# A change to a kernel

A Trainium2 kernel in Tile. Each change is traced through the code before it is run; then its result is given, and at the end why.

## The reference

~~~python
import numpy as np
def setup_inputs():
    batch, seq_len, d_model = (16, 2048, 256)
    return {'w': np.random.randn(d_model).astype(np.float32) * 0.1, 'u': np.random.randn(d_model).astype(np.float32), 'k': np.random.randn(batch, seq_len, d_model).astype(np.float32), 'v': np.random.randn(batch, seq_len, d_model).astype(np.float32)}
def reference(w: np.ndarray, u: np.ndarray, k: np.ndarray, v: np.ndarray) -> np.ndarray:
    batch, seq_len, d_model = k.shape
    output = np.zeros_like(v)
    for b in range(batch):
        aa = np.zeros(d_model, dtype=np.float32)
        bb = np.zeros(d_model, dtype=np.float32)
        pp = np.full(d_model, -1e+38, dtype=np.float32)
        for t in range(seq_len):
            kk = k[b, t, :].copy()
            vv = v[b, t, :].copy()
            ww = u + kk
            qq = np.maximum(pp, ww)
            e1 = np.exp(pp - qq)
            e2 = np.exp(ww - qq)
            output[b, t, :] = (e1 * aa + e2 * vv) / (e1 * bb + e2 + 1e-08)
            ww = pp - w + kk
            qq = np.maximum(ww, kk)
            e1 = np.exp(ww - qq)
            e2 = np.exp(kk - qq)
            aa = e1 * aa + e2 * vv
            bb = e1 * bb + e2
            pp = qq
    return output.astype(np.float32)
import numpy as _np_drawn
_drawn = setup_inputs
def setup_inputs():
    _np_drawn.random.seed(64133007)
    return _drawn()
~~~

## The kernel

This version passes the check below.

~~~python
from contextlib import ExitStack
import concourse.bass as bass
import concourse.tile as tile
from concourse import bass_utils, mybir
from concourse._compat import with_exitstack
F32 = mybir.dt.float32
F32R = mybir.dt.float32r
BF16 = mybir.dt.bfloat16
ALU = mybir.AluOpType
ACT = mybir.ActivationFunctionType
@with_exitstack
def kernel_body(
    ctx: ExitStack,
    tc: tile.TileContext,
    w: bass.AP,
    u: bass.AP,
    k: bass.AP,
    v: bass.AP,
    out: bass.AP,
):
    nc = tc.nc
    K = tc.keep_in_program_order
    PE, DVE, SC, POOL, SP = nc.tensor, nc.vector, nc.scalar, nc.gpsimd, nc.sync
    B, T, Dm = k.shape
    HS = 64
    TC = 2 * HS
    NST = T // TC
    D = 2 * Dm
    NP = 4 * NST
    RING = 12
    AHEAD = 6
    LAG = 9
    RS = 2.0 ** -20
    CAP = 54.0
    consts = ctx.enter_context(tc.tile_pool(name="consts", bufs=1))
    kpool = ctx.enter_context(tc.tile_pool(name="kpool", bufs=AHEAD))
    vpool = ctx.enter_context(tc.tile_pool(name="vpool", bufs=6))
    vbpool = ctx.enter_context(tc.tile_pool(name="vbpool", bufs=4))
    rpool = ctx.enter_context(tc.tile_pool(name="rpool", bufs=2))
    opool = ctx.enter_context(tc.tile_pool(name="opool", bufs=3))
    small = ctx.enter_context(tc.tile_pool(name="small", bufs=2))
    tiny = ctx.enter_context(tc.tile_pool(name="tiny", bufs=1))
    ps = ctx.enter_context(tc.tile_pool(name="ps", bufs=1, space=bass.MemoryType.PSUM))
    kr_of, vr_of, VB = {}, {}, {}
    def v_mode(n):
        return "dma" if n >= 9 and n % 4 == 2 else "dve"
    def load(n, kq=None, vq=None):
        c, p = divmod(n, 4)
        src = [x[4 * p:4 * p + 4, c * TC:(c + 1) * TC, :].rearrange("n t d -> t n d") for x in (k, v)]
        kr = kpool.tile([128, 4, Dm], F32, tag="kr", name="kr")
        K((kq or POOL).dma_start(out=kr, in_=src[0]))
        kr_of[n] = kr
        if v_mode(n) == "dma":
            vb = vbpool.tile([128, 4, Dm], BF16, tag="vb", name="vb")
            K(POOL.dma_start(out=vb, in_=src[1]))
            VB[n] = vb
        else:
            vr = vpool.tile([128, 4, Dm], F32, tag="vr", name="vr")
            K((vq or POOL).dma_start(out=vr, in_=src[1]))
            vr_of[n] = vr
    def matrix(name, dt):
        return consts.tile([128, 128], dt, tag=name, name=name)
    def fill(ap, value):
        K(DVE.memset(ap.bitcast(F32) if ap.dtype == F32R else ap, value))
    GE, NE = ALU.is_ge, ALU.not_equal
    def select(ap, cmp, fill, base, cm, pattern):
        K(POOL.affine_select(out=ap, in_=ap, pattern=pattern, compare_op=cmp,
                             fill=fill, base=base, channel_multiplier=cm))
    M1, I1, Lx, COf = [matrix(x, F32) for x in ("M1", "I1", "Lx", "COf")]
    wuf = consts.tile([128, 2, Dm], F32, tag="wuf", name="wuf")
    idle = consts.tile([128, D], BF16, tag="idle", name="idle")
    OH = consts.tile([128, 56], BF16, tag="OH", name="OH")
    Sel = consts.tile([128, 3, 2, 2, 4, 2], F32, tag="Sel", name="Sel")
    fill(M1, -1.0)
    fill(wuf, 0.0)
    load(0, SP, SP)
    for r, g0, x in ((0, 0, w), (1, 2, u)):
        K(SC.dma_start(out=wuf.rearrange("(g r) n d -> r g n d", r=32)[r, g0:4], in_=bass.AP(
            tensor=x.tensor, offset=x.offset, ap=[[0, 4 - g0], [0, 2], list(x.ap[0])])))
    K(SC.preload_act_table_set("natural_log_exp_and_others"))
    fill(I1, 0.0)
    fill(idle, 0.0)
    fill(Lx, 1.0)
    select(M1, GE, 0.0, -1, -1, [[1, 128]])
    select(I1, NE, 1.0, 0, -1, [[1, 128]])
    for q in range(2):
        K(POOL.iota(COf[64 * q:64 * q + 64, :], pattern=[[0, 2], [1, HS]], base=-HS // 2 - q, channel_multiplier=0,
                    allow_small_or_imprecise_dtypes=True))
    for g in (2, 3):
        select(COf, NE, 1.0, -32 * g - 1, 1, [[0, 128]])
    select(Lx, GE, 0.0, -1, -1, [[1, 128]])
    for h in range(2):
        select(Lx, NE, 1.0, -(HS * h + HS - 1), 1, [[0, 128]])
    for n in range(1, 3):
        load(n)
    NLE, NLZ, CO = matrix("NLE", F32R), matrix("NLZ", F32R), matrix("CO", F32R)
    K(DVE.tensor_scalar(NLE, M1, 0.5, None, ALU.add))
    for h in range(2):
        fill(NLE[HS * h:HS * h + HS, HS * (1 - h):HS * (2 - h)], 0.0)
    K(DVE.tensor_tensor(NLZ, NLE, I1, ALU.add))
    fill(Sel, 0.0)
    for j, r in ((0, 64), (1, 0), (2, 8)):
        for h in range(2):
            select(Sel[:, j, h], NE, 1.0, -r - h, 1, [[-16, 2], [-2, 4], [-32, 2]])
    for n in range(3, AHEAD):
        load(n)
    fill(OH, 0.0)
    for h in range(2):
        fill(OH[HS * h:HS * h + HS, 24 + h:25 + h], 1.0)
        fill(OH[HS * h:HS * h + 1, 32 + h:33 + h], 1.0)
    K(DVE.tensor_copy(CO, COf))
    for h in range(2):
        fill(Lx[HS * h:HS * h + HS, HS * (1 - h):HS * (2 - h)], 0.0)
    mats = {}
    for name, x, f in (("Id", I1, 1.0), ("IdN", I1, RS), ("L", Lx, 1.0), ("LN", Lx, RS)):
        mats[name] = matrix(name, BF16)
        K(DVE.tensor_single_scalar(mats[name], x, f, op=ALU.mult))
    mats["OH"], mats["Sel"] = OH, Sel.rearrange("p a h n c i -> p (a h) n (c i)")
    WU = consts.tile([128, D], F32R, tag="WU", name="WU")
    K(DVE.tensor_copy(WU, wuf.rearrange("p n d -> p (n d)")))
    EZR = consts.tile([128, 4, RING, 2, D], BF16, tag="EZR", name="EZR")
    KM = {}
    PS = ps.tile([128, 8, D], F32, tag="PS", name="PS")
    DENB, NUMB, MISC = PS[:, 4:6, :], PS[:, 6, :], PS[:, 7, :]
    TURNS = 9
    def half(n, z):
        j = (2 * n + z) % 3 if n < TURNS else z
        return PS[:, 2 * j:2 * j + 2, :]
    def ez(n):
        return EZR[:, :, n % RING]
    def round_k(n):
        km = consts.tile([128, 4, Dm], F32R, tag=f"km{n % 2}", name="km") if n < 2 else KM[n - 2]
        K(DVE.tensor_copy(km, kr_of.pop(n)))
        KM[n] = km
    def logs(n):
        km = KM[n].rearrange("p (i n) d -> p i (n d)", i=2)
        def rows(q):
            for i in range(2):
                g = 32 * (2 * q + i)
                K(PE.matmul(half(n, q)[:, i, :], CO[g:g + 32, :], WU[g:g + 32, :], start=True, stop=False,
                            tile_position=(g, 0), skip_group_check=True))
        def steps(q):
            for i in range(2):
                K(PE.matmul(half(n, q)[:, i, :], (NLE, NLZ)[q], km[:, i, :], start=False, stop=True,
                            skip_group_check=True))
        rows(0)
        rows(1)
        steps(0)
        steps(1)
    def exps(n):
        if n < TURNS:
            for q in range(2):
                K(SC.activation(ez(n)[:, q], half(n, q), ACT.Exp))
        else:
            K(SC.activation(ez(n)[:, 0:2], PS[:, 0:4, :].rearrange("p (q i) x -> p q i x", q=2), ACT.Exp))
    def cast_v(n):
        mode = v_mode(n)
        if mode == "dma":
            return
        vb = vbpool.tile([128, 4, Dm], BF16, tag="vb", name="vb")
        vr = vr_of.pop(n)
        if mode == "act":
            K(SC.activation(vb, vr, ACT.Copy))
        elif mode == "pool":
            K(POOL.tensor_copy(vb, vr))
        else:
            K(DVE.tensor_copy(vb, vr))
        VB[n] = vb
    def times_v(n):
        vb = VB.pop(n).rearrange("p (i n) d -> p i (n d)", i=2)
        K(DVE.tensor_mul(ez(n)[:, 2:4], ez(n)[:, 0:2], vb.unsqueeze(1).broadcast_to([128, 2, 2, D])))
    st = {}
    LL = consts.tile([128, 2, 2 * NST + 2, 32], F32, tag="LL", name="LL")
    A_of = [consts.tile([128, 8, 32], F32, tag=f"A{j}", name=f"A{j}") for j in range(2)]
    AB_of = [consts.tile([128, 2, 2, 32], F32, tag=f"AB{j}", name=f"AB{j}") for j in range(2)]
    CB_of = [consts.tile([128, 4, 128], BF16, tag=f"CB{j}", name=f"CB{j}") for j in range(2)]
    def state_start():
        for t in CB_of:
            K(DVE.memset(t, 0.0))
        K(DVE.memset(LL[:, 1, 1:2, :], 0.0))
        K(DVE.memset(A_of[1][:, 5:6, :], 100.0))
        K(DVE.memset(AB_of[0][:, :, 0, :], 0.0))
    def sums(n):
        c, p = divmod(n, 4)
        t = MISC[:, 0:Dm]
        for o in range(2):
            x = 24 - 16 * o - 2 * p
            for j in range(4):
                q, i = divmod(j, 2)
                K(PE.matmul(t[32 * j:32 * j + 32, :], mats["OH"][:, x:x + 32],
                            ez(n)[:, 2 * q, i, Dm * o:Dm * o + Dm],
                            start=p == 0 and o == 0, stop=p == 3 and o == 1,
                            tile_position=(0, 32 * j), skip_group_check=True))
    def copy_sums(c):
        ts = tiny.tile([128, Dm], F32, tag="ts", name="ts")
        if c == NST - 1:
            K(DVE.tensor_copy(ts, MISC[:, 0:Dm]))
        else:
            K(SC.activation(ts, MISC[:, 0:Dm], ACT.Copy))
        st[c, "ts"] = ts
    def turn(c):
        TS = MISC[:, Dm:Dm + 192].rearrange("p (a n e m) -> p a n e m", a=6, n=2, e=2)
        ts = st.pop((c, "ts"))
        for e in range(2):
            K(PE.matmul(TS[:, :, :, e, :], ts[:, 128 * e:128 * e + 128], mats["Sel"], start=True, stop=True,
                        skip_group_check=True))
        st[c, "TS"] = TS.rearrange("p a n e m -> p a (n e m)")
    def state_logs(c):
        K(SC.activation(LL[:, :, 2 * c + 2:2 * c + 4, :],
                        st[c, "TS"][:, 2:6, :].rearrange("p (a h) x -> p a h x", a=2), ACT.Ln))
    def state_offsets(c):
        A, last = A_of[c % 2], A_of[(c + 1) % 2]
        nF = tiny.tile([128, 2, 32], F32, tag="nF", name="nF")
        K(DVE.scalar_tensor_tensor(nF, LL[:, 1, 2 * c + 1:2 * c + 3, :], -1.0, LL[:, 1, 2 * c + 2:2 * c + 4, :],
                                   ALU.mult, ALU.subtract))
        for h in range(2):
            K(DVE.tensor_add(A[:, 6 + h, :], last[:, 5, :] if h == 0 else A[:, 4, :], nF[:, h, :]))
            K(DVE.scalar_tensor_tensor(A[:, 4 + h, :], LL[:, 0, 2 * c + 2 + h, :], -1.0, A[:, 6 + h, :],
                                       ALU.mult, ALU.min))
        K(DVE.tensor_sub(A[:, 0:2, :], A[:, 4:6, :], A[:, 6:8, :]))
        K(DVE.tensor_scalar(A[:, 2:4, :], A[:, 6:8, :], -1.0, CAP, ALU.mult, ALU.min))
    def state_weights(c):
        G = tiny.tile([128, 6, 32], F32, tag="G", name="G")
        K(SC.activation(G, A_of[c % 2][:, 0:6, :], ACT.Exp))
        st[c, "G"] = G
    def state_chain(c):
        G, TS = st[c, "G"], st.pop((c, "TS"))
        AB = AB_of[c % 2]
        tb = tiny.tile([128, 2, 2, 32], F32, tag="tb", name="tb")
        x = tiny.tile([128, 2, 32], F32, tag="x", name="x")
        K(DVE.tensor_mul(x, AB[:, :, 0, :], G[:, 0, :].unsqueeze(1).broadcast_to([128, 2, 32])))
        K(DVE.tensor_mul(tb, TS[:, 0:4, :].rearrange("p (a h) x -> p a h x", a=2),
                         G[:, 4:6, :].unsqueeze(1).broadcast_to([128, 2, 2, 32])))
        K(DVE.tensor_add(AB[:, :, 1, :], x, tb[:, :, 0, :]))
        CB = CB_of[c % 2]
        K(DVE.tensor_mul(bass.AP(tensor=CB.tensor, offset=CB.offset, ap=[list(CB.ap[0]), [64, 2], [32, 2], [129, 4], [4, 8]]),
                         AB.rearrange("p a h (b m) -> p a h b m", b=4),
                         G[:, 2:4, :].rearrange("p h (b m) -> p h b m", b=4).unsqueeze(1).broadcast_to([128, 2, 2, 4, 8])))
        st[c, "tb"] = tb
    def state_next(c):
        G, tb = st.pop((c, "G")), st.pop((c, "tb"))
        AB, nxt = AB_of[c % 2], AB_of[(c + 1) % 2]
        y = tiny.tile([128, 2, 32], F32, tag="y", name="y")
        K(DVE.tensor_mul(y, AB[:, :, 1, :], G[:, 1, :].unsqueeze(1).broadcast_to([128, 2, 32])))
        K(DVE.tensor_add(nxt[:, :, 0, :], y, tb[:, :, 1, :]))
    def turn_back(c):
        t = MISC[:, Dm:Dm + 128]
        for b in range(4):
            K(PE.matmul(t, CB_of[c % 2][:, b, :], mats["Id"], start=b == 0 and c == NST - 1, stop=b == 3,
                        skip_group_check=True))
        st[c, "CT"] = t
    def inject(c):
        cb = small.tile([128, 128], BF16, tag="cb", name="cb")
        K(DVE.tensor_copy(cb, st.pop((c, "CT"))))
        r0 = 4 * c % RING
        for q in range(2):
            for h in range(2):
                r, x = HS * h + HS - 1, 32 * (2 * q + h)
                K(SP.dma_start(
                    out=EZR[r:r + 1, 2 * (1 - q), r0:r0 + 4, :, :].rearrange("o p i (b x) -> o (p i b) x", b=4),
                    in_=cb[x:x + 32, :]))
    RD, OT = {}, {}
    def den(n):
        for m, q in (("L", 0), ("Id", 1)):
            for i in range(2):
                K(PE.matmul(DENB[:, i, :], mats[m], ez(n)[:, q, i, :], start=q == 0, stop=q == 1,
                            skip_group_check=True))
    def recip(n, between=lambda: None):
        rd = rpool.tile([128, 2, D], F32, tag="rd", name="rd")
        for i in (slice(0, 1), slice(1, 2)) if n == NP - 1 else (slice(0, 2),):
            K(SC.activation(rd[:, i, :], DENB[:, i, :], ACT.Ln, scale=RS))
            between()
            K(SC.activation(rd[:, i, :], rd[:, i, :], ACT.Exp, scale=-1.0))
        RD[n] = rd
    def num(n, bank, i):
        for m, q in (("LN", 2), ("IdN", 3)):
            K(PE.matmul(bank, mats[m], ez(n)[:, q, i, :], start=q == 2, stop=q == 3, skip_group_check=True))
    def mult(n, bank, i):
        if n not in OT:
            OT[n] = opool.tile([128, 4, Dm], F32, tag="ot", name="ot")
        o, rd = OT[n].rearrange("p (i n) d -> p i (n d)", i=2), RD[n]
        K(DVE.tensor_mul(o[:, i, :], bank, rd[:, i, :]))
    def store(n):
        c, p = divmod(n, 4)
        RD.pop(n)
        K(POOL.dma_start(out=out[4 * p:4 * p + 4, c * TC:(c + 1) * TC, :].rearrange("n t d -> t n d"),
                         in_=OT.pop(n)))
    def last_outputs(n, H):
        c, p = divmod(n, 4)
        for i in range(2):
            mult(n, H[:, i, :], i)
            for j, eng in ((0, SP), (1, SC)):
                b = 4 * p + 2 * i + j
                K(eng.dma_start(out=out[b, c * TC:(c + 1) * TC, :], in_=OT[n][:, 2 * i + j, :]))
    later = {}
    for c in range(NST):
        s = 4 * c + 3
        plan = [(s + 1, "act", copy_sums), (s + 1, "pe", turn),
                (s + 2, "act", state_logs), (s + 2, "chain", state_offsets),
                (s + 3, "act", state_weights), (s + 3, "chain", state_chain),
                (s + 4, "nums", turn_back), (s + 4, "mid", inject), (s + 4, "chain", state_next)]
        if c == NST - 1:
            plan = [(s, "last", copy_sums), (s + 1, "nums", turn),
                    (s + 1, "recip", state_logs), (s + 1, "mid", state_offsets),
                    (s + 2, "recip", state_weights), (s + 2, "mid", state_chain),
                    (s + 2, "pe", turn_back), (s + 2, "last", inject)]
        for slot, where, f in plan:
            later.setdefault((slot, where), []).append((f, c))
    def small_work(n, where):
        for f, c in later.pop((n, where), []):
            f(c)
    for _ in range(14):
        K(PE.matmul(MISC, idle[:, 0:128], idle, start=True, stop=True, skip_group_check=True))
    round_k(0)
    logs(0)
    cast_v(0)
    round_k(1)
    state_start()
    for n in range(NP + LAG + 2):
        q, qp = n - LAG, n - LAG - 1
        live, out_q, out_qp = n < NP, 0 <= q < NP, 0 <= qp < NP
        if n + AHEAD < NP:
            load(n + AHEAD)
        drain = n > NP
        if drain and out_qp:
            H = PS[:, 2 * (n % 2):2 * (n % 2) + 2, :]
            for i in range(2):
                num(qp, H[:, i, :], i)
        elif out_qp:
            num(qp, NUMB, 0)
        if q > 0 and out_q:
            den(q)
        if 0 < n < NP:
            sums(n - 1)
        small_work(n, "nums")
        if live:
            exps(n)
        small_work(n, "act")
        if q > 0 and out_q:
            recip(q, lambda: small_work(n, "recip"))
        if qp == NP - 1:
            last_outputs(qp, H)
        elif drain and out_qp:
            small_work(n, "mid")
            mult(qp, H, slice(0, 2))
            store(qp)
        elif out_qp:
            mult(qp, NUMB, 0)
        small_work(n, "mid")
        if n + 2 < NP:
            round_k(n + 2)
        if n + 1 < NP:
            cast_v(n + 1)
        if out_qp and not drain:
            num(qp, NUMB, 1)
            mult(qp, NUMB, 1)
            store(qp)
        small_work(n, "chain")
        if live:
            times_v(n)
        if n + 1 < NP:
            logs(n + 1)
        if q == 0:
            den(q)
            recip(q)
        if n == NP - 1:
            sums(n)
        small_work(n, "pe")
        small_work(n, "last")
    assert not later
_INS = ['w', 'u', 'k', 'v']
_OUTS = [((16, 2048, 256), 'float32')]
def kernel(**inputs):
    import numpy as _np
    import concourse.bacc as _bacc
    import concourse.tile as _tile
    from concourse import mybir as _mybir
    from concourse.bass_utils import run_bass_kernel_spmd as _run
    nc = _bacc.Bacc("TRN2", target_bir_lowering=False, num_devices=1)
    arrays, args = {}, []
    for name in _INS:
        a = _np.ascontiguousarray(inputs[name])
        if a.dtype.kind in "iu":
            a = a.astype(_np.int64)
        arrays[f"in_{name}_dram"] = a
        args.append(nc.dram_tensor(f"in_{name}_dram", a.shape, _mybir.dt.from_np(a.dtype), kind="ExternalInput").ap())
    for i, (shape, dtype) in enumerate(_OUTS):
        dt = _mybir.dt.from_np(_np.dtype(dtype))
        args.append(nc.dram_tensor(f"out_{i}_dram", shape, dt, kind="ExternalOutput").ap())
    with _tile.TileContext(nc) as tc:
        kernel_body(tc, *args)
    r = _run(nc, [arrays], core_ids=[0])
    got = tuple(r.results[0][f"out_{i}_dram"] for i in range(len(_OUTS)))
    return got[0]
~~~

## The check

Each version is built for the chip and then run in the instruction-level simulator with its race detector on. The run must end, and the outputs must be finite and agree with the reference within bounds. A version can fail by a data race, a semaphore race, a deadlock, NaN or inf, wrong values, a read of memory that it has not written, or a refusal by the build. The simulator fills memory that was never written with NaN and refuses most reads of bytes that still belong to an earlier tile. Tile gives a tile its slot at its first write; tiles of one tag take their slots in the order in which the code first writes them, while other ready work may be reordered; a deadlock over slots is found when the kernel is built.

## Change 1, to the kernel above

~~~diff
--- before.py
+++ after.py
@@ -68,12 +68,14 @@
                              fill=fill, base=base, channel_multiplier=cm))
     M1, I1, Lx, COf = [matrix(x, F32) for x in ("M1", "I1", "Lx", "COf")]
     wuf = consts.tile([128, 2, Dm], F32, tag="wuf", name="wuf")
-    idle = consts.tile([128, D], BF16, tag="idle", name="idle")
+    CB_of = [consts.tile([128, 4, 128], BF16, tag=f"CB{j}", name=f"CB{j}") for j in range(2)]
+    idle = CB_of[1].rearrange("p b x -> p (b x)")
     OH = consts.tile([128, 56], BF16, tag="OH", name="OH")
     Sel = consts.tile([128, 3, 2, 2, 4, 2], F32, tag="Sel", name="Sel")
     fill(M1, -1.0)
     fill(wuf, 0.0)
-    load(0, SP, SP)
+    for n in range(3):
+        load(n, SP, SP)
     for r, g0, x in ((0, 0, w), (1, 2, u)):
         K(SC.dma_start(out=wuf.rearrange("(g r) n d -> r g n d", r=32)[r, g0:4], in_=bass.AP(
             tensor=x.tensor, offset=x.offset, ap=[[0, 4 - g0], [0, 2], list(x.ap[0])])))
@@ -91,7 +93,7 @@
     select(Lx, GE, 0.0, -1, -1, [[1, 128]])
     for h in range(2):
         select(Lx, NE, 1.0, -(HS * h + HS - 1), 1, [[0, 128]])
-    for n in range(1, 3):
+    for n in range(3, AHEAD):
         load(n)
     NLE, NLZ, CO = matrix("NLE", F32R), matrix("NLZ", F32R), matrix("CO", F32R)
     K(DVE.tensor_scalar(NLE, M1, 0.5, None, ALU.add))
@@ -99,11 +101,9 @@
         fill(NLE[HS * h:HS * h + HS, HS * (1 - h):HS * (2 - h)], 0.0)
     K(DVE.tensor_tensor(NLZ, NLE, I1, ALU.add))
     fill(Sel, 0.0)
-    for j, r in ((0, 64), (1, 0), (2, 8)):
+    for j, r in ((0, 0), (1, 8), (2, 64)):
         for h in range(2):
             select(Sel[:, j, h], NE, 1.0, -r - h, 1, [[-16, 2], [-2, 4], [-32, 2]])
-    for n in range(3, AHEAD):
-        load(n)
     fill(OH, 0.0)
     for h in range(2):
         fill(OH[HS * h:HS * h + HS, 24 + h:25 + h], 1.0)
@@ -173,10 +173,8 @@
     LL = consts.tile([128, 2, 2 * NST + 2, 32], F32, tag="LL", name="LL")
     A_of = [consts.tile([128, 8, 32], F32, tag=f"A{j}", name=f"A{j}") for j in range(2)]
     AB_of = [consts.tile([128, 2, 2, 32], F32, tag=f"AB{j}", name=f"AB{j}") for j in range(2)]
-    CB_of = [consts.tile([128, 4, 128], BF16, tag=f"CB{j}", name=f"CB{j}") for j in range(2)]
     def state_start():
-        for t in CB_of:
-            K(DVE.memset(t, 0.0))
+        fill(CB_of[0], 0.0)
         K(DVE.memset(LL[:, 1, 1:2, :], 0.0))
         K(DVE.memset(A_of[1][:, 5:6, :], 100.0))
         K(DVE.memset(AB_of[0][:, :, 0, :], 0.0))
@@ -207,7 +205,7 @@
         st[c, "TS"] = TS.rearrange("p a n e m -> p a (n e m)")
     def state_logs(c):
         K(SC.activation(LL[:, :, 2 * c + 2:2 * c + 4, :],
-                        st[c, "TS"][:, 2:6, :].rearrange("p (a h) x -> p a h x", a=2), ACT.Ln))
+                        st[c, "TS"][:, 0:4, :].rearrange("p (a h) x -> p a h x", a=2), ACT.Ln))
     def state_offsets(c):
         A, last = A_of[c % 2], A_of[(c + 1) % 2]
         nF = tiny.tile([128, 2, 32], F32, tag="nF", name="nF")
@@ -229,7 +227,7 @@
         tb = tiny.tile([128, 2, 2, 32], F32, tag="tb", name="tb")
         x = tiny.tile([128, 2, 32], F32, tag="x", name="x")
         K(DVE.tensor_mul(x, AB[:, :, 0, :], G[:, 0, :].unsqueeze(1).broadcast_to([128, 2, 32])))
-        K(DVE.tensor_mul(tb, TS[:, 0:4, :].rearrange("p (a h) x -> p a h x", a=2),
+        K(DVE.tensor_mul(tb, TS.rearrange("p (a h) x -> p a h x", a=3)[:, 0:3:2],
                          G[:, 4:6, :].unsqueeze(1).broadcast_to([128, 2, 2, 32])))
         K(DVE.tensor_add(AB[:, :, 1, :], x, tb[:, :, 0, :]))
         CB = CB_of[c % 2]
@@ -254,11 +252,9 @@
         K(DVE.tensor_copy(cb, st.pop((c, "CT"))))
         r0 = 4 * c % RING
         for q in range(2):
-            for h in range(2):
-                r, x = HS * h + HS - 1, 32 * (2 * q + h)
-                K(SP.dma_start(
-                    out=EZR[r:r + 1, 2 * (1 - q), r0:r0 + 4, :, :].rearrange("o p i (b x) -> o (p i b) x", b=4),
-                    in_=cb[x:x + 32, :]))
+            K(SP.dma_start(
+                out=EZR[HS - 1:128:HS, 2 * q, r0:r0 + 4, :, :].rearrange("h p i (b x) -> h (p i b) x", b=4),
+                in_=cb[HS * q:HS * q + HS, :].rearrange("(h m) x -> h m x", h=2)))
     RD, OT = {}, {}
     def den(n):
         for m, q in (("L", 0), ("Id", 1)):
@@ -300,7 +296,7 @@
                 (s + 3, "act", state_weights), (s + 3, "chain", state_chain),
                 (s + 4, "nums", turn_back), (s + 4, "mid", inject), (s + 4, "chain", state_next)]
         if c == NST - 1:
-            plan = [(s, "last", copy_sums), (s + 1, "nums", turn),
+            plan = [(s + 1, "copy", copy_sums), (s + 1, "turn", turn),
                     (s + 1, "recip", state_logs), (s + 1, "mid", state_offsets),
                     (s + 2, "recip", state_weights), (s + 2, "mid", state_chain),
                     (s + 2, "pe", turn_back), (s + 2, "last", inject)]
@@ -309,62 +305,87 @@
     def small_work(n, where):
         for f, c in later.pop((n, where), []):
             f(c)
-    for _ in range(14):
-        K(PE.matmul(MISC, idle[:, 0:128], idle, start=True, stop=True, skip_group_check=True))
+    def idle_matmuls(n, bank):
+        for _ in range(n):
+            K(PE.matmul(bank, idle[:, 0:128], idle, start=True, stop=True, skip_group_check=True))
+    idle_matmuls(16, MISC)
     round_k(0)
     logs(0)
     cast_v(0)
     round_k(1)
     state_start()
-    for n in range(NP + LAG + 2):
+    for n in range(LAG):
+        load(n + AHEAD)
+        exps(n)
+        small_work(n, "act")
+        logs(n + 1)
+        if n:
+            sums(n - 1)
+        small_work(n, "nums")
+        small_work(n, "pe")
+        idle_matmuls(4, NUMB)
+        small_work(n, "mid")
+        small_work(n, "chain")
+        times_v(n)
+        cast_v(n + 1)
+        round_k(n + 2)
+    for n in range(LAG, NP):
         q, qp = n - LAG, n - LAG - 1
-        live, out_q, out_qp = n < NP, 0 <= q < NP, 0 <= qp < NP
         if n + AHEAD < NP:
             load(n + AHEAD)
-        drain = n > NP
-        if drain and out_qp:
-            H = PS[:, 2 * (n % 2):2 * (n % 2) + 2, :]
-            for i in range(2):
-                num(qp, H[:, i, :], i)
-        elif out_qp:
+        first = n == LAG
+        if not first:
             num(qp, NUMB, 0)
-        if q > 0 and out_q:
             den(q)
-        if 0 < n < NP:
+        if n % 4 == 0:
             sums(n - 1)
         small_work(n, "nums")
-        if live:
-            exps(n)
+        exps(n)
         small_work(n, "act")
-        if q > 0 and out_q:
-            recip(q, lambda: small_work(n, "recip"))
-        if qp == NP - 1:
-            last_outputs(qp, H)
-        elif drain and out_qp:
-            small_work(n, "mid")
-            mult(qp, H, slice(0, 2))
-            store(qp)
-        elif out_qp:
+        if not first:
+            recip(q)
             mult(qp, NUMB, 0)
         small_work(n, "mid")
         if n + 2 < NP:
             round_k(n + 2)
         if n + 1 < NP:
             cast_v(n + 1)
-        if out_qp and not drain:
+        else:
+            times_v(n)
+        if not first:
             num(qp, NUMB, 1)
             mult(qp, NUMB, 1)
             store(qp)
         small_work(n, "chain")
-        if live:
+        if n + 1 < NP:
             times_v(n)
-        if n + 1 < NP:
             logs(n + 1)
-        if q == 0:
+        else:
+            den(q + 1)
+        if first:
             den(q)
             recip(q)
-        if n == NP - 1:
-            sums(n)
+        if n % 4:
+            sums(n - 1)
+        small_work(n, "pe")
+    sums(NP - 1)
+    small_work(NP, "copy")
+    for n in range(NP, NP + LAG + 1):
+        q, qp = n - LAG, n - LAG - 1
+        H = PS[:, 2 * (n % 2):2 * (n % 2) + 2, :]
+        for i in range(2):
+            num(qp, H[:, i, :], i)
+        small_work(n, "turn")
+        if q < NP:
+            recip(q, lambda: small_work(n, "recip"))
+        if q + 1 < NP:
+            den(q + 1)
+        if qp == NP - 1:
+            last_outputs(qp, H)
+        else:
+            mult(qp, H, slice(0, 2))
+            store(qp)
+        small_work(n, "mid")
         small_work(n, "pe")
         small_work(n, "last")
     assert not later
~~~

### Trace

1. Hunks, in order.
 - `idle` becomes a view of `CB_of[1]`, which is now allocated early.
 - `load(0..2)` go to SP, `load(3..5)` to POOL.
 - `Sel` rows are reordered to (0, 8, 64).
 - `state_start` fills only `CB_of[0]`.
 - `state_logs` reads `TS[:, 0:4]`; `state_chain` takes `TS` blocks 0 and 2.
 - `inject` becomes two DMAs, each covering both halves h, into `EZR` partitions 63 and 127.
 - The last chunk's plan uses the new places "copy" and "turn".
 - The single loop is split into a warm-up (n = 0..8), a main loop (9..63) and a drain (64..73). The calls to `sums`, `logs`, `den`, `times_v` and `cast_v` move.

2. `idle` aliasing. `CB_of[1]` is [128, 4, 128] bf16, so the view is [128, 512], equal to `D`. `fill(idle, 0.0)` zeroes it once, and `fill(CB_of[0], 0.0)` covers the other. The question is whether an idle matmul reads weights after `state_chain(1)` has written `CB_of[1]`. That chain runs at slot s+3 = 10, and the idle matmuls end at n = 8; c = 0 writes `CB_of[0]` at slot 6. The operand is zero throughout. The write touches only the columns of step 4 offset by b, so the zeros elsewhere persist as `turn_back` needs.

3. `Sel` against its readers. `sums` puts group 0 on partitions 0..63 and group 2 (times v) on 64..127. Within 32 rows, `OH` places full sums at 2p+h (+16 for o = 1) and first-row values at 8+2p+h. The new `TS` blocks are 0 = sums, 1 = first rows, 2 = v sums. `state_logs` takes blocks 0 and 1, filling `LL[:, 0]` and `LL[:, 1]` as before. `rearrange(... a=3)[:, 0:3:2]` gives sums, then v sums, so `AB` now has the denominator at a = 0. `inject` sends `cb[0:64]` to group 0 and `cb[64:128]` to group 2. The swap is consistent.

4. `inject` access patterns. The destination starts at partition 63 with step 64; its leading dimension alone carries partitions, the form already used for `wuf` with step 32. The source `cb[...].rearrange("(h m) x -> h m x", h=2)` has m, a later dimension, stepping one partition. The Trainium skill's DMA page states that an SBUF-side pattern whose non-leading dim steps whole partitions mis-addresses on the chip. Here h and m are a plain split, with steps 32 rows and 1 row, and would merge into one dimension of 64 rows; whether the builder merges them is not in the printed lines. It remains a possible fault, first met at slot 7.

5. Load slots. `kpool` has 6 buffers; `load(6)` at n = 0 reuses the slot of `kr` 0, read by `round_k(0)` before the loop. `vr` 0 is read by `cast_v(0)`, also before it. For n < 9, `times_v(n)` now precedes `cast_v(n+1)`, which only frees `vb` slots sooner. No new cycle appears.

6. Warm-up order. Each trip runs `exps(n)`, `small_work(n, "act")`, `logs(n + 1)`, `if n: sums(n - 1)`, then "nums", "pe", "mid", "chain". The question is whether the work at "act" reads something that `sums` still has to write.
 - For c = 0, s = 3, so the unchanged plan entry `(s + 1, "act", copy_sums)` runs at slot 4.
 - Trips: n = 1 issues `sums(0)`, n = 2 `sums(1)`, n = 3 `sums(2)`.
 - At n = 4, `copy_sums(0)` is written first and `sums(3)` after it.
 
 The removed loop had `if 0 < n < NP: sums(n - 1)` ahead of "act". The main loop keeps this for n = 12, 16, ... through `if n % 4 == 0: sums(n - 1)` before `exps`. The warm-up has no such line.

7. What `copy_sums(0)` then reads. Tile orders the copy against the matmuls in traced order, so the copy into `ts` precedes `sums(3)` and sees only p = 0, 1, 2. `sums(0)` wrote all 32 rows of each j with start, and `OH` is zero in the columns that land on rows of p = 3. Rows 6, 7, 14, 15, 22, 23, 30, 31 of each group of 32 are therefore written, and hold exact zeros. There is no read of unwritten memory. `sums(3)` adds its rows later into `MISC`, but `ts` is already taken, and `sums(4)` restarts the bank with `start=p == 0 and o == 0`.

8. Following the zeros. `turn(0)` at slot 4 "pe" multiplies `ts` by `Sel`; for c index 3 (p = 3) the selected rows are zero, so those `TS` columns are exactly 0 in every block. At slot 5 `state_logs(0)` applies `ACT.Ln` to `TS[:, 0:4]`, giving Ln(0) = -inf in `LL[:, 0]` and `LL[:, 1]`.
 In `state_offsets(0)`:
 - `nF[0]` = -0 - (-inf) = +inf.
 - `A[:, 6]` = 100 + inf = +inf.
 - `A[:, 4]` = min(+inf, +inf) = +inf.
 - `A[:, 0] = A[:, 4] - A[:, 6]` = inf - inf = NaN.
 
 `state_weights` takes `Exp` of it, and `G[:, 0]` is NaN. It multiplies `AB`, passes `CB`, and `turn_back` spreads NaN across the sum, since 0 times NaN is NaN in a matmul. `inject` then puts it into `EZR`.

9. Same place for c = 1: s = 7, `copy_sums(1)` at slot 8 before `sums(7)`. This repeats the loss. From c = 2 (slot 12) the main loop orders it correctly, but `LL` and `A` carry the bad values on.

10. Remaining places. The last chunk: `sums(NP - 1)`, then `small_work(NP, "copy")` and "turn" at n = 64; "recip" and "mid" at 64 and 65, "pe" and "last" at 65 are all called, so `assert not later` holds. In the drain, `recip(q)` precedes `den(q + 1)`, and `den(55)` at n = 63 supplies the first `recip(55)` at n = 64. `num(qp)` into the `PS` halves alternates with n. `times_v(63)` in the else branch of n = 63 precedes its consumer `sums(63)`.

11. Weighing. The misplaced `copy_sums` is certain on every schedule, because dependencies follow the written order. It meets its first effect at slot 5, ahead of the `inject` source pattern at slot 7, which depends on an unseen builder step. The logarithm of an exact zero is expected to produce -inf and then NaN for the batches of p = 3, so the forecast is non-finite values.

Verdict before the run: it produces NaN or inf (chance of passing: 4 in 100).

### Result

The version produced NaN or inf.

~~~text
NonfiniteError: dt.float32@PS_187_set+3840:[[4096, 128], [1, 128]]_acted has 4096 nonfinite elements, 25%
~~~

## Trying a fix

Steps 6 to 8 found this. Column 3840 of `PS` is `MISC[:, Dm:]`, where `TS` lies; the 128 columns that `state_logs` reads hold 25% zeros, the p = 3 batches. A repair must write `sums(n - 1)` ahead of "act"; delaying `copy_sums` would endanger `turn`.

~~~diff
--- before.py
+++ after.py
@@ -317,9 +317,9 @@
     for n in range(LAG):
         load(n + AHEAD)
+        if n:
+            sums(n - 1)
         exps(n)
         small_work(n, "act")
         logs(n + 1)
-        if n:
-            sums(n - 1)
         small_work(n, "nums")
         small_work(n, "pe")
~~~

`sums(3)` and `sums(7)` now precede the copies at slots 4 and 8, so `ts` holds all four p values and `Ln` sees no zeros. At slot 5 `sums(4)` clears only written-bits over `TS`, before `turn_back(0)` as in the passing kernel. No slot or space count changes. The main risk is the hidden one: the two-dimension partition source in `inject`, first reached at slot 7. Chance of passing: 86 in 100.

The patched version stopped with an error in the simulator.

~~~text
ValueError: cb_480: access pattern [[4096, 2], [1, 4096]] at element offset 0, with 2-byte elements, spans bytes [0, 8192) of each partition, counted from the tensor's first byte there, but the tensor's bytes there are [0, 256). On trn2 a run past the end does not wrap into the next partition: it lands on whatever is allocated after the tensor in the same one. Keep the access inside the tensor, or allocate one tensor that covers the whole range
~~~

### A second try, on top of the first

The run shows the first fault gone: `TS` no longer gives non-finite logarithms, and a second fault that it hid now shows, in `inject`, the fault left open in step 4. In the message, `cb` has rows of 128 two-byte elements, hence bytes [0, 256). The source view "h m x" has h stepping 32 rows, 4096 elements, and m with x makes a run of 4096 elements, 8192 bytes. Offset 0 is q = 0. Only dim 0 of an SBUF operand selects partitions, so that run leaves the row instead of walking 32 partitions. The `rearrange` on `in_` set it off. A repair can let the source's dim 0 walk the 32 partitions of one (q, h), each DMA filling one `EZR` row, while keeping the new group `2 * q`. The destination's step of 64 was legal but goes with the split.

~~~diff
--- before.py
+++ after.py
@@ -253,7 +253,9 @@
         r0 = 4 * c % RING
         for q in range(2):
-            K(SP.dma_start(
-                out=EZR[HS - 1:128:HS, 2 * q, r0:r0 + 4, :, :].rearrange("h p i (b x) -> h (p i b) x", b=4),
-                in_=cb[HS * q:HS * q + HS, :].rearrange("(h m) x -> h m x", h=2)))
+            for h in range(2):
+                r, x = HS * h + HS - 1, 32 * (2 * q + h)
+                K(SP.dma_start(
+                    out=EZR[r:r + 1, 2 * q, r0:r0 + 4, :, :].rearrange("o p i (b x) -> o (p i b) x", b=4),
+                    in_=cb[x:x + 32, :]))
     RD, OT = {}, {}
     def den(n):
~~~

Each source is now a plain 32-partition slice and each destination one row, the forms that the passing kernel used. Rows 0 to 63 of `cb` carry the denominator state and reach group 0; rows 64 to 127 reach group 2. That matches `den` and `num`. Four DMAs per chunk replace two, and no space is added. The risk left is an unseen fault in later slots or in the drain; its written order traces cleanly. Chance of passing: 91 in 100.

The patched version passed the check.

The patched version passed in the simulator and was not run on a chip. The two patches together cure both faults; the first try's run had already moved the stop from `TS` to `cb`. The second patch gives up the two-DMA form of `inject`: four are issued per chunk again. "delaying `copy_sums` would endanger `turn`" is false: `small_work(n, "act")` after `sums(n - 1)` still precedes `small_work(n, "pe")`, so that place would serve too.

## Why change 1 failed

Two rules decide the case. The first comes from the code and Tile: dependencies follow the written order, so a copy traced before a matmul does not wait for it. Before the change, `if 0 < n < NP: sums(n - 1)` ahead of "act" protected `copy_sums`. A chip would be harmed too (not run): the state would lack the p = 3 sums whatever Ln returns for zero.

The second is on the Trainium skill's DMA page and in the second message: the SBUF side of a DMA like this one takes its partitions from dim 0 alone, and a later step runs on inside the partition. The slices `cb[x:x + 32, :]`, with the 32 partitions in dim 0, protected `inject`. On a chip the source view of the change would read past the row of `cb`.

The trace in hindsight. The forecast was right. Steps 6 to 8 decided it: copy before `sums(3)`, exact zeros, then Ln. The first message stops at Ln's output, so the NaN that step 8 follows through `state_offsets` and `G`, and the repeat in step 9, were not run. Step 4 left a doubt that rested on whether the builder merges h and m of the source pattern. The failing version did not settle it, since its run stopped before `inject`. The first try's run did: h stayed a dimension of its own, m and x were joined into one run, and the access was refused. So change 1 carried a second fault, and step 4 had named its rule.

To carry over. When one loop is split into phases, list for each phase the order of every producer and of the deferred work that reads it, and run the first trip where the deferred work is due; under Tile a read traced before its write does not wait for it. When DMAs are merged, check that on the SBUF side the leading dimension alone steps partitions, and do not count on the builder to fold a split partition dimension back.
